# A change to a kernel

A Trainium2 kernel in raw Bass. Each change is traced through the code before it is run; then its result is given, and at the end why.

## The inputs

From the reference program:

~~~python
D_MODEL = 1024
BATCH = 1
SEQ = 512
DEPTH = 1
GRID_W = 64
N_Q_HEADS = 16
N_KV_HEADS = 4
HEAD_DIM = 64
ROPE_THETA = 10000.0
Q_BLOCK = 128
SSD_EXPAND = 2
D_INNER = SSD_EXPAND * D_MODEL
SSD_HEAD_DIM = 64
N_SSD_HEADS = D_INNER // SSD_HEAD_DIM
N_SSD_GROUPS = 4
D_STATE = 128
D_CONV = 5
CHUNK = 128
D_FF = 4 * D_MODEL
EPS = 1e-6
ATTN_Q_DIM = N_Q_HEADS * HEAD_DIM
ATTN_KV_DIM = N_KV_HEADS * HEAD_DIM
CONV_DIM = D_INNER + 2 * N_SSD_GROUPS * D_STATE
D_IN_PROJ = ATTN_Q_DIM + 2 * ATTN_KV_DIM + CONV_DIM + D_INNER + 2 * N_SSD_HEADS + 2 * D_MODEL
DEPTH_2 = 2
N_A = max(1, DEPTH_2 // 2)
N_B = DEPTH_2 - N_A
D_RNN = 1280
RNN_BLOCKS = 10
RNN_BW = D_RNN // RNN_BLOCKS
CONV_WIDTH = 4
LRU_C = 8.0
N_HEADS = 8
QK_NOPE = 128
QK_ROPE = 64
V_DIM = 128
KV_RANK = 256
Q_RANK = 384
ATTN_SCALE = (QK_NOPE + QK_ROPE) ** -0.5
_drawn_inputs = setup_inputs
def setup_inputs(seed=0):
    out = dict(first_inputs(seed))
    for name, value in second_inputs(seed + 1).items():
        if name != "x":
            out[name + "_2"] = value
    return out
def setup_inputs(seed=0):
    import zlib
    import numpy as np
    out = dict(_drawn_inputs(seed))
    spreads = {}
    factors = {'norm1_w': 8.0,
     'norm2_w': 5.822,
     'q_norm_w': 8.0,
     'k_norm_w': 8.0,
     'conv_b': 8.0,
     'ssd_D': 8.0,
     'ssd_norm_w': 8.0,
     'norm_a_2': 4.027,
     'b_rg_2': 8.0,
     'b_ig_2': 8.0,
     'norm_kv_2': 8.0,
     'kv_norm_2': 8.0,
     'norm_b_2': 8.0,
     'q_norm_2': 8.0,
     'final_norm_2': 2.839}
    for name, (base, spread) in spreads.items():
        noise = np.random.default_rng([zlib.crc32(name.encode()), seed]).standard_normal(out[name].shape)
        drawn = base * np.exp(spread * noise) if base else spread * noise
        out[name] = __import__('jax').numpy.asarray(drawn.astype(out[name].dtype))
    for name, factor in factors.items():
        out[name] = (out[name] * factor).astype(out[name].dtype)
    return out
~~~

## The kernel

This version passes the check below. Parts that the changes do not touch are left out, as marked.

~~~python
from contextlib import ExitStack
import concourse.bass as bass
from concourse import mybir
F32 = mybir.dt.float32
F32R = mybir.dt.float32r
BF16 = mybir.dt.bfloat16
ALU = mybir.AluOpType
ACT = mybir.ActivationFunctionType
AX = mybir.AxisListType.X
P = 128
D_MODEL, SEQ = 1024, 512
N_Q, N_KV, HD = 16, 4, 64
# ... lines 13 to 19 left out
KT = D_MODEL // P
NCH = SEQ // P
PAIRS = D_INNER // P
PPG = PAIRS // N_GROUPS
# ... lines 24 to 27 left out
RT = D_RNN // P
# ... lines 29 to 35 left out
SLAB = BPS * P
RAW_RING, RING = 4, 7
# ... lines 38 to 80 left out
def plan():
# ... lines 82 to 132 left out
    for part in range(2):
        for m in range(KT):
            tile(("oa", part, m), RNN_HALF)
# ... lines 136 to 159 left out
TILES, ORDER, N_SLABS = plan()
# ... lines 161 to 175 left out
CONV_AT = {n: q for q, n in enumerate(CONV)}
NORMS = ([("n1", KT), ("ssd", PAIRS)] + [(name, 1) for name in QK] + [("n2", KT), ("na", KT), ("nkv", KT), ("ckv", CKT), ("cq", CQT), ("fin", KT)])
NORM_AT, STAT_AT, _n = {}, {}, 0
for _j, (_name, _w) in enumerate(NORMS):
    NORM_AT[_name], STAT_AT[_name] = _j, (_n, _w)
    _n += _w
TOKEN_NORMS = [name for name, _ in NORMS if name not in QK_AT]
ROOT_AT = {name: j for j, name in enumerate(TOKEN_NORMS)}
POOLED = {"ssd": PAIRS - 1, "n2": KT - 2, "na": KT - 1, "nkv": KT - 1, "fin": KT - 2}
POOL_AT, SUM_AT, SQ_USED, _p, _s = {}, {}, [], 0, 0
for _name, _w in NORMS:
    POOL_AT[_name] = _p
    for _k in range(_w):
        if _name == "n1":
# ... lines 190 to 192 left out
            _p += _k > 0
            SQ_USED.append(("pool", max(_p, POOL_AT[_name] + 1)))
        else:
            _s += 1
            SQ_USED.append(("pe", _s))
    SUM_AT[_name] = _s
ADA_W = 2 * D_MODEL
ADA_G = 3
# ... lines 201 to 206 stand in the diff
LAST_IN_BANK0 = [n for n in TILES if BANK_OF[n][0] == 0 and n in QK_AT or n == ("ga", N_EARLY - 2) and BANK_OF[n][0] == 0][-1]
LAST_TILE = {}
for _name in TILES:
    _, _at, _b = TILES[_name]
    for _s in range(_at // BPS, (_at + _b - 1) // BPS + 1):
        LAST_TILE[_s] = TILES[_name][0]
class Steps:
    def __init__(self, eng, sem):
# ... lines 215 to 218 left out
    def settle(self):
        self.eng.wait_ge(self.sem, self.n)
def build(nc, d):
    with ExitStack() as ctx:
        stack = [ctx]
        def sb(name, shape, dt=F32):
            return stack[-1].enter_context(nc.sbuf_tensor(name, shape, dt))
        def sem(name):
            return ctx.enter_context(nc.semaphore(name))
# ... lines 228 to 233 left out
        raw = [sb(f"w_raw{b}", [P, SLAB]) for b in range(RAW_RING)]
        whi = [sb(f"w_hi{b}", [P, SLAB], F32R) for b in range(RING)]
        wlo = [sb(f"w_lo{b}", [P, SLAB], F32R) for b in range(RING)]
        xF = sb("x_stream", [P, KT, SEQ])
        aH, aL = sb("a_hi", [P, KT, SEQ], F32R), sb("a_lo", [P, KT, SEQ], F32R)
# ... lines 239 to 247 left out
        std, rstd, rs_ssd = sb("std", [P, SEQ]), sb("rstd", [P, SEQ]), sb("rstd_ssd", [P, SEQ])
        roots = sb("roots_by_token", [P, NCH * len(TOKEN_NORMS)])
        ident, trif, trib, ones, blk64 = (cst[:, i * P:(i + 1) * P] for i in range(5))
        identb, mask_kq, mask_qk = (cstb[:, i * P:(i + 1) * P] for i in range(3))
        def col(name, i=0, n=1):
            a = PCOL[name][0] + i
            return prm[:, a:a + n]
        modc, gain1, gain2 = small[:, 0:48], small[:, 48:56], small[:, 56:64]
        csl, cth, eps = small[:, 64:72], small[:, 72:80], small[:, 80:81]
# ... lines 257 to 260 left out
        with Arena():
            ga_early = sb("gates_early", [P, N_EARLY, SEQ])
            with Arena():
                piece = [sb(f"ada_piece{b}", [P, 2, HALF_W]) for b in range(KT)]
# ... lines 265 to 293 left out
            with Arena():
                cH, cL = sb("c_hi", [P, KT, SEQ], F32R), sb("c_lo", [P, KT, SEQ], F32R)
                piece2 = [sb(f"ada2_piece{b}", [P, ADA_W]) for b in range(2)]
                acc2 = [sb(f"ada2_acc{b}", [P, ADA_W]) for b in range(2)]
# ... lines 298 to 308 left out
        with Arena():
            rope2 = (rs_ssd, rstd)
            turned_q = std
# ... lines 312 to 316 left out
            knH, knL, qnH, qnL = ([sb(f"{n}{b}", [P, SEQ], F32R) for b in range(2)]
                                  for n in ("knope_hi", "knope_lo", "qnope_hi", "qnope_lo"))
            vm = sb("v_tok", [P, NCH, VHEADS, V_DIM])
            rstd_kv, gate_x3, den_sum = (sb(n, [P, SEQ]) for n in ("rstd_kv", "gate_third", "prob_sum"))
            G = [t[4], t[5], gate_x3]
            PT2 = sb("probs2", [P, NCH, SEQ])
            ckf = PT2[:, 0:CQT, :]
        bank = [ctx.enter_context(nc.psum_tensor(f"bank{i}", [P, SEQ], F32)) for i in range(8)]
        PST = bank[2]
# ... lines 326 to 333 stand in the diff
        s_in, s_x, s_rope, s_x2, s_out = sem("inputs_in"), [sem(f"x_in{b}") for b in range(2)], sem("rope_in"), sem("x_again"), sem("out_done")
        w_in = [sem(f"slab_in{b}") for b in range(RAW_RING)]
        hi_done, lo_done = sem("slab_hi"), sem("slab_lo")
        gemm_done = sem("tile_done")
        evac = [sem(f"tile_evacuated{b}") for b in range(8)]
        v_step, a_step = sem("vector_step"), sem("scalar_step")
        vec_prep = sem("vector_prep")
        ada_in, ada2_in = ([sem(f"{n}{b}") for b in range(w)] for n, w in (("ada_in", KT), ("ada2_in", 2)))
        ada_acc, ada_red, mod_ready = sem("ada_added"), sem("ada_reduced"), sem("mod_ready")
        c_th, c_ready = sem("silu_c"), sem("silu_c_ready")
        mod_sum, mod_kept, mod_turned, mod1_ready = (sem(n) for n in ("mod1_rows", "mod1_rows_kept", "mod1_turned", "mod1_ready"))
        n1_added = sem("n1_squares_added")
        sq_ready, stat_mm, std_ready, rstd_ready = sem("square"), sem("square_summed"), sem("std"), sem("rstd")
        rows_ready, rows_kept, qk_std, qk_inv = sem("rstd_rows"), sem("rstd_rows_kept"), sem("qk_std"), sem("qk_rstd")
        sq_added = sem("squares_added")
        nfull = sem("normed")
        hiA, hiB, hiC, hiY, hiK, hiX = (sem(f"hi_{n}") for n in "ABCYKX")
        rdyA, rdyB, rdyC, rdyY, rdyK, rdyX = (sem(f"ready_{n}") for n in "ABCYKX")
# ... lines 352 to 385 left out
        def wait_tile(eng, name):
            eng.wait_ge(gemm_done, TILES[name][0] + 1)
# ... lines 388 to 390 left out
        def gb(name):
            return bank[BANK_OF[name][0]]
# ... lines 393 to 398 left out
        block = ctx.enter_context(nc.Block())
        @block.sync
        def _(sp):
            for n, dst in (("prm", prm), ("cst", cst), ("cstb", cstb), ("tb", tbc)):
                src = d[n].partition_broadcast(P) if n == "tb" else d[n]
                sp.dma_start(dst[:, :], src).then_inc(s_in, 16)
            for half in range(2):
                k = slice(half * KT // 2, (half + 1) * KT // 2)
# ... lines 407 to 413 stand in the diff
                for b in range(RAW_RING):
                    sp.wait_ge(lo_done, s0 + (b - RAW_RING + 1))
                    sp.dma_start(raw[b][:, :], d["ws"][bass.ds(s0 + b, 1)].rearrange("o p n -> (o p) n"))\
                        .then_inc(w_in[b], 16)
            for s in range(whole, N_SLABS):
                sp.wait_ge(lo_done, s - RAW_RING + 1)
                sp.dma_start(raw[s % RAW_RING][:, :], d["ws"][s]).then_inc(w_in[s % RAW_RING], 16)
            for m in range(KT):
                sp.wait_ge(fin_ready, m + 1)
                sp.dma_start(d["out"][m], xF[:, m, :]).then_inc(s_out, 16)
            sp.wait_ge(s_out, 16 * KT)
        @block.gpsimd
        def _(pool):
            def fill_attention():
                parts = [(vv[:, :, :, HD:HD + 1], 1.0)]
                parts += [(r32(kH[g][HD:HD + 1, :]), 1.0) for g in range(N_KV)]
                for n, (part, value) in enumerate(parts):
                    nc.gpsimd.memset(part, value).then_inc(fills, 1)
                    pool.wait_ge(fills, n + 1)
            def add_square(norm, k):
                n, step = STAT_AT[norm][0] + k, POOL_AT[norm] + k - 1
                pool.wait_ge(sq_ready, n + 1)
                if k == 1:
                    at = list(POOLED).index(norm)
                    pool.wait_ge(stat_mm, SUM_AT[list(POOLED)[at - 1] if at else "n1"])
# ... lines 439 to 461 left out
            for h in range(N_HEADS):
                last = ("gh", h + 2) if h + 2 < N_HEADS else ("qn", min(h + 1, N_HEADS - 1))
                at = (TILES[last][1] + TILES[last][2] - 1) // BPS + (1 if h + 2 < N_HEADS else RAW_RING)
# ... lines 465 to 473 left out
            def mask_exponents(i):
                for dd in range(2):
                    half, sign = Dm[:, 2 * dd:2 * dd + 2, :].rearrange("p r (c l) -> p (r c) l", c=NCH), 1 - 2 * dd
                    pool.wait_ge(raw_exp, 2 * i + dd + 1)
                    nc.gpsimd.affine_select(half, half, pattern=[[0, 2 * NCH], [sign, P]], compare_op=ALU.is_ge, fill=-1e30,
# ... lines 479 to 485 left out
            def low(n, done):
                b = n % RING
                pool.wait_ge(hi_done, done)
                nc.gpsimd.tensor_tensor(wlo[b][:, :], raw[n % RAW_RING][:, :], r32(whi[b][:, :]), ALU.subtract)\
# ... lines 490 to 516 left out
        def _(act):
# ... lines 518 to 520 left out
            def hi_upto(s):
                while state["hi"] <= min(s, N_SLABS - 1):
                    n = state["hi"]
                    act.wait_ge(w_in[n % RAW_RING], 16 * (n // RAW_RING + 1))
                    if n >= RING:
                        act.wait_ge(gemm_done, LAST_TILE.get(n - RING, 0) + 1)
                    A(whi[n % RING][:, :], raw[n % RAW_RING][:, :], ACT.Copy).then_inc(hi_done, 1)
                    state["hi"] += 1
            def tile_in(name):
                hi_upto(slab_of(name) + AHEAD)
# ... lines 531 to 537 left out
            def root(norm, scale):
                act.wait_ge(stat_mm, SUM_AT[norm])
                A(by_token(norm), PST[:, 0:NCH], ACT.Sqrt, bias=eps, scale=scale).then_inc(std_ready, 1)
            def keep_rows(norm, out):
                act.wait_ge(rows_ready, ROOT_AT[norm] + 1)
                A(out[:, :], PST[:, :], ACT.Copy).then_inc(rows_kept, 1)
            act.wait_ge(s_in, 64)
            act.wait_ge(vec_prep, 1)
            A(cth, col("c", 0, KT), ACT.Tanh, scale=0.5).then_inc(c_th, 1)
            for k in range(KT):
                if k % (KT // 2) == 0:
# ... lines 549 to 565 stand in the diff
                tile_in(name)
                wait_evac(act, name)
                if q >= 2:
                    act.wait_ge(conv_done, q - 1)
                A(t[2 + q % 2][:, :], t[q % 2][:, :], ACT.Tanh).then_inc(conv_th, 1)
            def gate_early(name):
                tile_in(name)
                inc_evac(A(ga_early[:, name[1], :], gb(name)[:, :], ACT.Tanh, scale=0.5), name)
            def z_act(i):
# ... lines 575 to 579 left out
            inc_evac(A(dtF, gb(("dt",))[0:R2, :], ACT.Copy), ("dt",))
# ... lines 581 to 586 left out
            hi_upto(slab_of(("C", 0)) + AHEAD)
# ... lines 588 to 590 left out
            A(csF, YP[0:R2, :], ACT.Copy).then_inc(cs_sb, 1)
# ... lines 592 to 605 left out
            def gated_high(i):
                act.wait_ge(yz_ready, i + 1)
                A(bH[:, i % KT, :], t_yz[i % 2], ACT.Copy, scale=w05[:, i:i + 1]).then_inc(hiB, 1)
                square("ssd", i, t_yz[i % 2], 0.5)
            for i in range(PAIRS):
                g = i // PPG
                if i % PPG == 0:
                    act.wait_ge(bt_done, g + 1)
                    A(BT[:, :, :], STB[:, :], ACT.Copy).then_inc(bt_ev, 1)
# ... lines 615 to 618 left out
                if between(i):
                    hi_upto(slab_of(between(i)[0]) + AHEAD)
                if i == 0:
                    act.wait_ge(lncs_ready, 1)
                for r in range(4):
                    h = (r // 2) * N_SSD + 2 * i + r % 2
                    for c in range(NCH):
                        w = slice(c * P, (c + 1) * P)
                        ins = A(Dm[:, r, w], csB[:, r, w], ACT.Identity, bias=lnCs[:, c, h:h + 1])
# ... lines 628 to 630 left out
                A(XS[2][:, :, :], XT[:, :], ACT.Copy).then_inc(x_kept, 1)
# ... lines 632 to 640 left out
                for name in between(i):
# ... lines 642 to 645 left out
                    elif name[0] == "so":
                        hi_upto(slab_of(name) + AHEAD)
# ... lines 648 to 651 left out
            hi_upto(slab_of(("so", N_GROUPS - 1, KT - 1)) + AHEAD)
# ... lines 653 to 656 left out
            def qk_copy(name):
# ... lines 658 to 662 left out
                inc_evac(A(t[j % 2][:, :], gb(name)[:, :], ACT.Copy, scale=col(name[0] + "n")), name)
            def qk_root(name):
# ... lines 665 to 671 left out
                A(out[:, :], PST[:, :], ACT.Sqrt, bias=eps).then_inc(qk_std, 1)
            def max_row(h):
                act.wait_ge(rows_done, h + 1)
                A(qL[h % Q_RING][HD:HD + 1, :], ROW[0:1, :], ACT.Copy, scale=-1.0).then_inc(row_ready, 1)
# ... lines 676 to 695 left out
            def round_pair(u):
                act.wait_ge(turned, u + 1)
                A(bH[:, u, :], OT[:, :], ACT.Copy).then_inc(hiB, 1)
# ... lines 699 to 714 left out
            def ada2_load(p):
                if p >= KT + 2:
                    act.wait_ge(ada_acc, p - KT - 1)
                act.dma_start(piece2[p % 2][:, :], d["ada"][p]).then_inc(ada2_in[p % 2], 16)
# ... lines 719 to 722 left out
            for m in range(KT):
# ... lines 724 to 732 left out
                A(cH[:, m, :], t[4 + m % 2][:, :], ACT.Copy, scale=0.5).then_inc(hiC, 1)
# ... lines 734 to 737 left out
            act.dma_start(xF[:, :, :], d["x"]).then_inc(s_x2, 16)
# ... lines 739 to 743 left out
            for k in range(KT):
                act.wait_ge(nfull, KT + k + 1)
                A(aH[:, k, :], t[k % 2][:, :], ACT.Identity, bias=modc[:, 3 * KT + k:3 * KT + k + 1]).then_inc(hiA, 1)
            for f in range(FQ):
# ... lines 748 to 755 left out
                for m in range(KT):
                    hi_upto(slab_of(("m2", f, m)) + AHEAD)
                    if f == FQ - 1:
                        wait_evac(act, ("m2", f, m))
                        A(aH[:, m, :], xF[:, m, :], ACT.Copy, scale=col("na", m)).then_inc(hiA, 1)
# ... lines 761 to 764 left out
            def conv_first(n):
# ... lines 766 to 769 left out
                A(xacc[n % XB][:, :], gb(("xb", n))[:, :], ACT.Identity, scale=col("cw2", 3 * RT + n),
                  bias=col("cb2", n)).then_inc(c20, 1)
            def conv_hi(n):
# ... lines 773 to 775 left out
                A(xH[n % XB][:, :], xacc[n % XB][:, :], ACT.Copy).then_inc(hiX, 1)
            def gates(n):
# ... lines 778 to 786 left out
                inc_evac(A(t[4 + n % 2][:, :], gb(("ig", n))[:, :], ACT.Tanh, scale=0.5,
                           bias=hbr[:, RT + n:RT + n + 1]), ("ig", n))
                wait_evac(act, ("rg", n))
                A(t2[:, n, :], t[2][:, :], ACT.Tanh, scale=nsp[:, n:n + 1], bias=nsp[:, n:n + 1]).then_inc(t2_done, 1)
                if n:
                    act.wait_ge(am1_done, n)
                A(t[3][:, :], t[2][:, :], ACT.Exp, scale=nsp2[:, n:n + 1], bias=nsp2[:, n:n + 1]).then_inc(a_exp, 1)
            def roots(first, count):
# ... lines 795 to 803 left out
                for n in range(first, first + count):
                    A(t2[:, n, :], t2[:, n, :], ACT.Identity, bias=ones[:, 0:1]).then_inc(a_full, 1)
# ... lines 806 to 811 left out
            def gate_hi(n):
                act.wait_ge(y2_ready, n + 1)
                dst, ev = (bH[:, n, :], hiB) if n < KT else (yH[n - KT][:, :], hiY)
                A(dst, yF[:, :], ACT.Copy, scale=0.5).then_inc(ev, 1)
# ... lines 816 to 838 left out
            for m in range(KT):
                hi_upto(slab_of(("oa", 1, m)) + AHEAD)
                wait_evac(act, ("oa", 1, m))
                A(aH[:, m, :], xF[:, m, :], ACT.Copy, scale=col("nkv", m)).then_inc(hiA, 1)
# ... lines 843 to 845 left out
            for part in range(2):
                act.dma_start(rope2[part][:, :], d["rope2"][part]).then_inc(rope2_in, 16)
            hi_upto(slab_of(("ck", 0)) + AHEAD)
            for k in range(KT):
# ... lines 850 to 853 left out
                A(bH[:, k, :], xF[:, k, :], ACT.Copy, scale=col("nb", k)).then_inc(hiB, 1)
# ... lines 855 to 866 left out
            for i in range(CKT):
                act.wait_ge(ck_x, i + 1)
                A(ckH[:, i, :], t[i % 2][:, :], ACT.Copy).then_inc(hiK, 1)
# ... lines 870 to 883 left out
            def key_hi(h):
                tile_in(("kn", h))
                A(knH[h % 2][:, :], gb(("kn", h))[:, :], ACT.Copy).then_inc(kn_hi, 1)
            def query_hi(h):
                tile_in(("qn", h))
                A(qnH[h % 2][:, :], gb(("qn", h))[:, :], ACT.Copy).then_inc(qn_hi, 1)
            def max_row2(h):
                act.wait_ge(rows2, h + 1)
                A(qrL[h % 2][QK_ROPE:QK_ROPE + 1, :], M[0][0:1, :], ACT.Copy, scale=-1.0).then_inc(row2, 1)
            def round_head(h):
                act.wait_ge(yb, h + 1)
                A(aH[:, h, :], t[2][:, :], ACT.Copy, scale=0.5).then_inc(hiA, 1)
            for i in range(CQT):
                act.wait_ge(ck_x, CKT + i + 1)
                A(cqH[:, i, :], t[i % 2][:, :], ACT.Copy).then_inc(hiK, 1)
# ... lines 899 to 927 left out
            for m in range(KT):
                hi_upto(slab_of(("ob", m)) + AHEAD)
                wait_evac(act, ("ob", m))
                square("fin", m, xF[:, m, :])
            root("fin", 1.0 / D_MODEL)
        @block.tensor
        def _(pe):
            mm = nc.tensor.matmul
# ... lines 936 to 941 left out
            def weights(name):
                _, at, blocks = TILES[name]
                for n in range(at, at + blocks):
                    if n == at or n % BPS == 0:
                        pe.wait_ge(lo_done, n // BPS + 1)
                    yield n // BPS % RING, (n % BPS) * P
            def split_mm(out, lh, ll, rh, rl, first, last):
                mm(out, lh, rh, start=first, stop=False)
                mm(out, lh, rl, start=False, stop=False)
                return mm(out, ll, rh, start=False, stop=last)
            def feature_tile(name, hi, lo, ready=None, mid=None):
                start(name)
                blocks = TILES[name][2]
                for k, (b, o) in enumerate(weights(name)):
                    if ready:
                        pe.wait_ge(*(ready(k) if callable(ready) else (ready[0], ready[1] + k + 1)))
                    ins = split_mm(gb(name)[:, :], whi[b][:, o:o + P], wlo[b][:, o:o + P], hi(k), lo(k), k == 0,
                                   k == blocks - 1)
                    if mid and k == blocks // 2 - 1:
                        mid()
                ins.then_inc(gemm_done, 1)
            def tile_pair(names, hi, lo, ready):
# ... lines 964 to 966 left out
                for k, parts in enumerate(zip(*(weights(name) for name in names))):
                    pe.wait_ge(*ready(k))
                    for name, (b, o) in zip(names, parts):
                        ins = split_mm(gb(name)[:, :], whi[b][:, o:o + P], wlo[b][:, o:o + P], hi(k), lo(k), k == 0,
                                       k == blocks - 1)
                        if k == blocks - 1:
                            ins.then_inc(gemm_done, 1)
            def in_a(k):
                return aH[:, k, :]
            def in_a_lo(k):
                return aL[:, k, :]
# ... lines 978 to 981 left out
            def sum_squares(src, first, last):
                for c in range(NCH):
                    ins = mm(PST[:, c:c + 1], src[:, c * P:(c + 1) * P], ones[:, 0:1], start=(first and c == 0),
# ... lines 985 to 996 left out
            def qk_stat(name):
# ... lines 998 to 1003 left out
                mm(PST[:, :], blk64, sq[n % 2][:, :], start=True, stop=True).then_inc(stat_mm, 1)
            def rows(norm):
                pe.wait_ge(rstd_ready, ROOT_AT[norm] + 1)
                r = by_token(norm)
                for c in range(NCH):
                    ins = nc.tensor.transpose(PST[:, c * P:(c + 1) * P], r[:, c:c + 1].broadcast_to([P, P]), ident)
                ins.then_inc(rows_ready, 1)
            def ada_reduce(src, j):
                pe.wait_ge(ada_acc, KT * j)
                if j > 1:
                    pe.wait_ge(mod_ready, j - 1)
# ... lines 1015 to 1050 stand in the diff
            ins.then_inc(dt_turned, 1)
            feature_tile(("B", 0), in_a, in_a_lo)
            feature_tile(("C", 0), in_a, in_a_lo)
            pe.wait_ge(a_ready, 1)
            for c in range(NCH):
                for dd, tri in ((0, trif), (1, trib)):
                    r = slice(dd * N_SSD, (dd + 1) * N_SSD)
                    mm(STB[:, c * R2 + dd * N_SSD:c * R2 + (dd + 1) * N_SSD], tri, aT[:, c, r], start=True, stop=True)
                    mm(YP[r, c * P:(c + 1) * P], aT[:, c, r], tri, start=True, stop=True)
                ins = mm(STF[:, c * R2:(c + 1) * R2], ones, aT[:, c, :], start=True, stop=True)
            ins.then_inc(cs_done, 1)
            feature_tile(("xs", 0), in_a, in_a_lo)
            feature_tile(("z", 0), in_a, in_a_lo)
            pe.wait_ge(decb, 1)
            pe.wait_ge(tot_e, 1)
            def mixer_tile(name, mid=None):
                if name[0] != "so":
                    feature_tile(name, in_a, in_a_lo)
                    return
                half = name[1] % 2 * PPG
                feature_tile(name, lambda k: bH[:, half + k, :], lambda k: bL[:, half + k, :], (rdyB, PPG * name[1]), mid)
            for i in range(PAIRS):
# ... lines 1073 to 1077 left out
                for c in range(NCH):
                    ins = nc.tensor.transpose(XT[:, c * P:(c + 1) * P], xsF[i % 2][:, c * P:(c + 1) * P], ident)
                ins.then_inc(xt_done, 1)
                if pg == 0:
# ... lines 1082 to 1085 left out
                    for c in range(NCH):
                        ins = nc.tensor.transpose(STB[:, c * P:(c + 1) * P], BF[g % 2][:, c * P:(c + 1) * P], ident)
                    ins.then_inc(bt_done, 1)
                    for c in range(NCH):
                        w = slice(c * P, (c + 1) * P)
                        ins = mm(STF[:, w], BF[g % 2][:, w], CF[g % 2][:, w], start=True, stop=True)
# ... lines 1092 to 1101 left out
                for c in range(NCH - 1):
                    mm(STF[:, c * P:(c + 1) * P], BT[:, c, :], XS[0][:, c, :], start=True, stop=True)
                    ins = mm(STB[:, c * P:(c + 1) * P], BT[:, c + 1, :], XS[1][:, c + 1, :], start=True, stop=True)
# ... lines 1105 to 1113 left out
                halves = [slice(hh * HD, (hh + 1) * HD) for hh in range(2)]
                for c in range(NCH):
                    w = slice(c * P, (c + 1) * P)
                    for hh, hp in enumerate(halves):
                        mm(YP[hp, w], XS[2][:, c, hp], Dm[:, hh, w], start=True, stop=False)
                    if c:
                        for hh, hp in enumerate(halves):
                            ins = mm(YP[hp, w], prev[:, 0, c - 1, hp], Ex[:, hh, w], start=False, stop=(c == NCH - 1))
                    if c < NCH - 1:
                        for hh, hp in enumerate(halves):
                            ins = mm(YP[hp, w], prev[:, 1, c, hp], Ex[:, 2 + hh, w], start=False, stop=True)
                ins.then_inc(y_done, 1)
            pe.wait_ge(nfull, KT)
# ... lines 1127 to 1129 left out
            def value_tiles():
                blk = list(weights(("v", 0)))
                for c in range(NCH):
                    start(("v", c))
                    for k in range(KT):
                        b, o = blk[KVT * k]
                        ins = split_mm(gb(("v", c))[:, 0:W2], aH[:, k, c * P:(c + 1) * P], aL[:, k, c * P:(c + 1) * P],
                                       whi[b][:, o:o + W2], wlo[b][:, o:o + W2], k == 0, k == KT - 1)
                    ins.then_inc(gemm_done, 1)
# ... lines 1139 to 1156 left out
            def scores(h, c):
# ... lines 1158 to 1166 left out
                mm(S[n % 2][:, :], kH[g][:, w], qL[b][:, :], start=False, stop=True).then_inc(qk_done, 1)
# ... lines 1168 to 1248 left out
            for kind, n in RNN_STEPS:
# ... lines 1250 to 1252 left out
                elif (kind, n) == ("xb", 0):
                    pe.wait_ge(nfull, 2 * KT)
# ... lines 1255 to 1285 left out
            def values_tiles(g):
                w4 = VHEADS * V_DIM
                blk = list(weights(("vh", g, 0)))
                for c in range(NCH):
# ... lines 1290 to 1296 left out
                    ins.then_inc(gemm_done, 1)
# ... lines 1298 to 1305 left out
            def scores_for_max2(h, i):
# ... lines 1307 to 1323 left out
                mm(M[i % 2][:, w], identb, mask_qk, start=False, stop=True).then_inc(mxd2, 1)
# ... lines 1325 to 1329 left out
            def scores2(h):
                b = h % 2
                pe.wait_ge(row2, h + 1)
                for c in range(NCH):
# ... lines 1334 to 1341 left out
                    mm(S[n % 2][:, w], identb, mask_kq, start=False, stop=True).then_inc(qk2, 1)
            def values2(h, c):
# ... lines 1344 to 1347 left out
                mm(OP[:, q], vm[:, c, h % VHEADS, :], PT2[:, c, q], start=(c == 0), stop=(c == NCH - 1)).then_inc(pv2, 1)
            def denominator(h):
# ... lines 1350 to 1353 left out
                mm(DEN[:, P:SEQ], ones, den_sum[:, P:SEQ], start=True, stop=True).then_inc(den_done, 1)
# ... lines 1355 to 1360 left out
            feature_tile(("gh", 1), in_b, in_b_lo)
# ... lines 1362 to 1366 left out
            for h in range(N_HEADS):
                scores2(h)
                if h + 1 < N_HEADS:
# ... lines 1370 to 1373 left out
                    if h + 2 < N_HEADS:
                        feature_tile(("gh", h + 2), in_b, in_b_lo)
# ... lines 1376 to 1386 left out
            tile_pair((("ob", 0), ("ob", 1)), in_a, in_a_lo, lambda k: (rdyA, 4 * KT + k + 1))
            for m in range(2, KT):
                feature_tile(("ob", m), in_a, in_a_lo)
# ... lines 1390 to 1393 left out
        def _(ve):
# ... lines 1395 to 1399 left out
            v(V.tensor_scalar(w05, col("ssdn", 0, PAIRS), 0.5, None, ALU.mult))
            V.tensor_scalar(hbr, prm[:, PCOL["brg"][0]:PCOL["brg"][0] + 2 * RT], 0.5, None, ALU.mult).then_inc(vec_prep, 1)
            V.scalar_tensor_tensor(lt[:, 0:RT], col("lam", 0, RT), -1.0, col("lam", 0, RT), ALU.mult, ALU.min)\
                .then_inc(lam_e, 1)
            ve.wait_ge(c_th, 1)
            v(V.tensor_scalar(csl, cth, 0.5, 0.5, ALU.mult, ALU.add))
            v.settle()
            V.tensor_tensor(csl, csl, col("c", 0, KT), ALU.mult).then_inc(c_ready, 1)
            ve.wait_ge(c_ready, 1)
            def ada_add(p, into):
# ... lines 1410 to 1412 left out
                if k == 0:
                    V.tensor_scalar(into[:, :], src[:, :], csl[:, 0:1], None, ALU.mult).then_inc(ada_acc, 1)
                else:
                    ve.wait_ge(ada_acc, p - KT)
                    V.scalar_tensor_tensor(into[:, :], src[:, :], csl[:, k:k + 1], into[:, :], ALU.mult,
                                           ALU.add).then_inc(ada_acc, 1)
            def ada_finish(j):
                ve.wait_ge(ada_red, j)
                w = slice(2 * KT * j, 2 * KT * (j + 1))
                V.tensor_tensor(modc[:, w], ADA[:, 0:2 * KT], col("bada", 2 * KT * j, 2 * KT), ALU.add)\
# ... lines 1423 to 1427 left out
            def wait_rows(norm):
                ve.wait_ge(rows_ready, ROOT_AT[norm] + 1)
            def norm_split(n0, gain, hi, lo, hi_sem, hi0, rdy, shift=None):
# ... lines 1431 to 1438 left out
                for k in range(KT):
# ... lines 1440 to 1442 left out
                    V.scalar_tensor_tensor(t[k % 2][:, :], xF[:, k, :], gain(k), PST[:, :], ALU.mult, ALU.mult)\
                        .then_inc(nfull, 1)
# ... lines 1445 to 1447 left out
            def gain_low(norm, k, lo, hi, hi_sem, hi0, rdy):
                ve.wait_ge(hi_sem, hi0 + k + 1)
                V.scalar_tensor_tensor(lo[:, k, :], xF[:, k, :], col(norm, k), r32(hi[:, k, :]), ALU.mult, ALU.subtract)\
                    .then_inc(rdy, 1)
            for k in range(1, KT):
                ve.wait_ge(sq_ready, k + 1)
                if k > 1:
                    ve.wait_ge(n1_added, k - 1)
# ... lines 1456 to 1481 stand in the diff
                v(V.reciprocal(p, p))
                v.settle()
                v(V.scalar_tensor_tensor(z, e, 2.0, p, ALU.mult, ALU.mult))
                v.settle()
                v(V.scalar_tensor_tensor(z2, z, 0.25, z, ALU.mult, ALU.mult))
                v.settle()
                v(V.tensor_scalar(p, z2, 1.0 / (2 * LOG_TERMS + 1), None, ALU.mult))
                v.settle()
                for k in range(LOG_TERMS - 1, 0, -1):
                    v(V.scalar_tensor_tensor(p, p, 1.0 / (2 * k + 1), z2, ALU.add, ALU.mult))
                    v.settle()
                v(V.scalar_tensor_tensor(p, p, 1.0, z, ALU.add, ALU.mult))
                v.settle()
            def conv_taps(name):
# ... lines 1496 to 1501 left out
                v.settle()
                for n, j in enumerate((0, 1, 3, 4)):
                    sh = j - 2
                    o = slice(max(0, -sh), SEQ - max(0, sh))
                    s = slice(max(0, sh), SEQ + min(0, sh))
                    ins = V.scalar_tensor_tensor(out[:, o], src[:, s], cwh[:, j * 24 + i:j * 24 + i + 1], out[:, o],
                                                 ALU.mult, ALU.add)
                    if n < 3:
                        v(ins)
                        v.settle()
# ... lines 1512 to 1526 left out
            bias = tbc[:, None, 0:R2].broadcast_to([P, NCH, R2])
            v(V.tensor_tensor(dtT[:, :, :], psum, bias, ALU.add))
            v.settle()
# ... lines 1530 to 1533 left out
            v.settle()
            V.tensor_scalar(lnT[:, :, :], dtT[:, :, :], 1e-37, None, ALU.max).then_inc(dt_floor, 1)
            ve.wait_ge(sp_e, 2)
            V.scalar_tensor_tensor(aT[:, :, :], dtT[:, :, :], -1.0, tbc[:, None, R2:2 * R2].broadcast_to([P, NCH, R2]),
# ... lines 1538 to 1543 left out
            v.settle()
# ... lines 1545 to 1552 left out
            v.settle()
            conv_silu(("xs", 0))
            z_gate(0)
            def so_evac(name):
                _, g, m = name
                wait_tile(ve, name)
                if g == 0:
                    inc_evac(V.tensor_copy(xF[:, m, :], gb(name)[:, :]), name)
                else:
                    inc_evac(V.tensor_tensor(xF[:, m, :], xF[:, m, :], gb(name)[:, :], ALU.add), name)
# ... lines 1563 to 1567 left out
            for i in range(PAIRS):
# ... lines 1569 to 1573 left out
                for n, (buf, tab, dd) in enumerate(((XS[0], wS, 0), (XS[1], wS, 1))):
                    h0 = dd * N_SSD + 2 * i
                    ins = V.tensor_tensor(buf[:, :, :].rearrange("p c (h d) -> p c h d", h=2), xt,
                                          tab[:, :, h0:h0 + 2, None].broadcast_to([P, NCH, 2, HD]), ALU.mult)
# ... lines 1578 to 1630 left out
                V.scalar_tensor_tensor(yz, yz, col("ssdD", i), YP[:, :], ALU.mult, ALU.add).then_inc(y_ev, 1)
# ... lines 1632 to 1644 left out
            def qk_inverse(name):
                ve.wait_ge(qk_std, QK_AT[name] + 1)
                V.reciprocal(rstd[:, :], std[:, :]).then_inc(qk_inv, 1)
# ... lines 1648 to 1683 left out
            def share(h):
# ... lines 1685 to 1693 left out
                V.tensor_tensor(out, o[:, :, 0:HD], inv[:, :, None].broadcast_to([P, NCH, HD]), ALU.mult).then_inc(o_ev, 1)
# ... lines 1695 to 1738 left out
            for m in range(KT):
# ... lines 1740 to 1754 left out
                V.tensor_tensor(out[:, :], out[:, :], xF[:, m, :], ALU.add).then_inc(mrg, 1)
# ... lines 1756 to 1804 left out
            ve.wait_ge(rdyA, 3 * KT)
# ... lines 1806 to 2002 left out
            def split_head(h):
                ve.wait_ge(hiA, 4 * KT + h + 1)
                V.scalar_tensor_tensor(aL[:, h, :], t[2][:, :], 0.5, r32(aH[:, h, :]), ALU.mult, ALU.subtract)\
                    .then_inc(rdyA, 1)
                ve.wait_ge(rdyA, 4 * KT + h + 1)
# ... lines 2008 to 2015 left out
            for h in range(N_HEADS):
# ... lines 2017 to 2031 left out
                v.settle()
# ... lines 2033 to 2041 left out
            for m in range(KT):
                V.scalar_tensor_tensor(xF[:, m, :], xF[:, m, :], col("fin", m), PST[:, :], ALU.mult, ALU.mult)\
                    .then_inc(fin_ready, 1)
def kernel(x, c, w_ada, b_ada, norm1_w, norm2_w, w_in, q_norm_w, k_norm_w, conv_w, conv_b, A_log, dt_bias, ssd_D,
# ... lines 2046 to 2049 left out
    import numpy as np
    import concourse.bacc as bacc
    from concourse.bass_utils import run_bass_kernel_spmd
    f32 = np.float32
    def arr(a):
        return np.asarray(a, f32)
    w_in, w_in_b, w_in_a = arr(w_in)[0], arr(w_in_b_2)[0], arr(w_in_a_2)[0]
    w_so, w_wa, w_wo = arr(w_ssd_out)[0], arr(w_attn_out)[0], arr(w_o)[0]
    w_m1, w_m2, w_oa, w_ob = arr(w_mlp1)[0], arr(w_mlp2)[0], arr(w_out_a_2)[0], arr(w_out_b_2)[0]
    w_rg, w_ig, w_dkv = arr(w_rg_2)[0], arr(w_ig_2)[0], arr(w_dkv_2)
    w_uk, w_uv, w_uq = arr(w_uk_2), arr(w_uv_2), arr(w_uq_2)[0]
# ... lines 2061 to 2072 left out
    turn_order = np.arange(QK_ROPE).reshape(2, 2, HR // 2).transpose(1, 0, 2).ravel()
    def matrix(name):
        kind, i = name[0], name[1] if len(name) > 1 else 0
        return {
            "dt": lambda: np.pad(cols(w_in, o_dt, 0, 2 * N_SSD), ((0, 0), (0, P - 2 * N_SSD))), "B": lambda: cols(w_in, o_B, i),
            "C": lambda: cols(w_in, o_C, i), "xs": lambda: cols(w_in, o_xs, i), "z": lambda: cols(w_in, o_z, i),
            "so": lambda: cols(w_so[PPG * P * i:PPG * P * (i + 1)], 0, name[2]),
            "k": lambda: cols(w_in, o_k, i), "v": lambda: cols(w_in, o_v, 0, N_KV * HD), "q": lambda: cols(w_in, 0, i),
            "ga": lambda: cols(w_in, o_ga, i), "gs": lambda: cols(w_in, o_gs, i), "wa": lambda: cols(w_wa, 0, i),
# ... lines 2082 to 2085 left out
            "kr": lambda: np.pad(w_dkv[:, KV_RANK:][:, turn_order], ((0, 0), (0, P - QK_ROPE))), "cq": lambda: cols(w_in_b, 0, i),
            "qr": lambda: np.concatenate([w_uq[:, h, QK_NOPE:][:, turn_order] for h in (2 * i, 2 * i + 1)], axis=1), "kn": lambda: w_uk[:, i],
            "qn": lambda: w_uq[:, i, :QK_NOPE], "vh": lambda: w_uv[:, VHEADS * i:VHEADS * (i + 1)].reshape(KV_RANK, VHEADS * V_DIM), "gh": lambda: cols(w_in_b, Q_RANK, i),
            "ob": lambda: cols(w_ob, 0, i)}[kind]()
    stream = np.zeros((P, N_SLABS * SLAB), f32)
    at = 0
    for name, blocks in ORDER:
        if name != "pad":
            w = matrix(name)
            stream[:, at:at + blocks * P] = w.reshape(-1, P, w.shape[1]).transpose(1, 0, 2).reshape(P, -1)
        at += blocks * P
    stream = np.ascontiguousarray(stream.reshape(P, N_SLABS, SLAB).transpose(1, 0, 2))
    def feat(a):
        return arr(a).reshape(-1, P).T
    vectors = {
        "norm1": feat(norm1_w), "norm2": feat(norm2_w), "qn": feat(np.tile(arr(q_norm_w).ravel(), P // HD)),
        "kn": feat(np.tile(arr(k_norm_w).ravel(), P // HD)), "cw": feat(conv_w), "cb": feat(conv_b),
        "ssdD": feat(np.repeat(arr(ssd_D).ravel(), HD)), "ssdn": feat(ssd_norm_w), "na": feat(norm_a_2),
        "cw2": feat(conv_w_2), "cb2": feat(conv_b_2), "brg": feat(b_rg_2), "big": feat(b_ig_2),
        "lam": feat(lru_lambda_2), "nkv": feat(norm_kv_2), "kvn": feat(kv_norm_2), "nb": feat(norm_b_2),
        "qn2": feat(q_norm_2), "fin": feat(final_norm_2), "bada": feat(b_ada), "c": feat(c)}
    prm = np.ascontiguousarray(np.concatenate([vectors[n] for n, _ in _PRM], axis=1))
    r, s = np.arange(P)[:, None], np.arange(P)[None, :]
    blk = (r // HD == s // HD) / HD
    cst = np.concatenate([r == s, r <= s, r >= s, np.ones((P, P)), blk], axis=1).astype(f32)
    cstb = np.concatenate([r == s, np.where(s >= r, 0.0, -1e30), np.where(s <= r, 0.0, -1e30)], axis=1)
    cstb = cstb.astype(ml_dtypes.bfloat16)
    tok = np.arange(SEQ, dtype=f32)
    dim = np.arange(P) % HD
    half = HD // 2
    freq = 10000.0 ** (-2.0 * (dim % half % (half // 2)) / half)
    pos = np.where((dim < half)[:, None], tok[None] // 64, tok[None] % 64)
    ang = (pos.astype(f32) * freq[:, None].astype(f32)).astype(np.float64)
    sign = np.where(dim % half < half // 2, -1.0, 1.0)[:, None]
    rope1 = np.ascontiguousarray(np.stack([np.cos(ang), sign * np.sin(ang)], axis=1).astype(f32))
    dim = np.tile(turn_order, P // QK_ROPE)
    freq = 10000.0 ** (-2.0 * (dim % HR) / QK_ROPE)
# ... lines 2123 to 2134 stand in the diff
         for n, a in inputs.items()}
    d["cs"] = nc.dram_tensor("cs_scratch", (2 * N_SSD, SEQ), F32, kind="Internal").ap()
    d["out"] = nc.dram_tensor("out", (KT, P, SEQ), F32, kind="ExternalOutput").ap()
    build(nc, d)
    res = run_bass_kernel_spmd(nc, [inputs], core_ids=[0])
    out = np.asarray(res.results[0]["out"]).reshape(D_MODEL, SEQ)
    return np.ascontiguousarray(out.T)[None]
~~~

## The check

Each version is built for the chip and then run in the instruction-level simulator with its race detector on. The run must end, and the outputs must be finite and agree with the reference within bounds. A version can fail by a data race, a semaphore race, a deadlock, NaN or inf, wrong values, a read of memory that it has not written, or a refusal by the build. The simulator fills memory that was never written with NaN and refuses most reads of bytes that still belong to an earlier tile.

## Change 1, to the kernel above

~~~diff
--- before.py
+++ after.py
@@ -201,6 +201,9 @@
 HALF_W = ADA_W // 2
 ROW_GROUPS = 4
 ROW_W = HALF_W // ROW_GROUPS
+PART_W = HALF_W // 4
+PART_KT = PART_W // P
+N_PARTS = 4
 SWAP = [i ^ 16 for i in range(32)]
 def slab_of(name):
     return TILES[name][1] // BPS
@@ -326,8 +329,11 @@
         XT, STF, STB, YP = bank[3:7]
         M, S, OP, DEN = bank[3:5], bank[5:7], bank[7], bank[4]
         ADA = bank[7]
-        MOD_ROWS, MOD_TURNED = bank[3:5], (bank[7], bank[6])
-        mod_rows = std[:, :].rearrange("p (h n) -> p h n", h=2)
+        SCALE_ROWS, SCALE_TURNED = bank[3], bank[7]
+        SHIFT_ROWS, SHIFT_TURNED = bank[4:6], (bank[6], bank[7])
+        scale_rows = std[:, 0:ROW_W]
+        shift_rows = [std[:, (q + 2) % 4 * P:((q + 2) % 4 + 1) * P] for q in range(N_PARTS)]
+        shift_turned = [SHIFT_TURNED[q % 2][:, (2 * (q % 2) + q // 2) * P:(2 * (q % 2) + q // 2 + 1) * P] for q in range(N_PARTS)]
         ROW, OQ, OT = bank[0], (bank[7], bank[1]), bank[2]
         zth = [t[4][:, :], t[5][:, :]]
         t_yz = [xsF[0][:, :], xsF[1][:, :]]
@@ -407,7 +413,9 @@
                 sp.dma_start(xF[:, k, :], d["x"][:, k, :]).then_inc(s_x[half], 16)
             for p in range(KT):
                 sp.dma_start(piece[p][:, :, :], d["ada"][p].rearrange("p (k n) -> p k n", k=2)).then_inc(ada_in[p], 16)
-            for s in range(RAW_RING):
+                if p == KT // 2:
+                    sp.dma_start(raw[0][:, :], d["ws"][0]).then_inc(w_in[0], 16)
+            for s in range(1, RAW_RING):
                 sp.dma_start(raw[s][:, :], d["ws"][s]).then_inc(w_in[s], 16)
             whole = (N_SLABS - RAW_RING + 1) // RAW_RING * RAW_RING
             with sp.Fori(RAW_RING, whole, RAW_RING) as s0:
@@ -549,17 +557,28 @@
                     act.wait_ge(s_x[k // (KT // 2)], 16)
                 square("n1", k, xF[:, k, :])
             root("n1", 1.0 / D_MODEL)
-            def keep_mod_rows(half):
-                act.wait_ge(mod_sum, half + 1)
-                A(mod_rows[:, half, :], MOD_ROWS[half][:, 0:ROW_W], ACT.Copy).then_inc(mod_kept, 1)
+            def keep_mod_rows(n):
+                act.wait_ge(mod_sum, n + 1)
+                if n == 0:
+                    ins = A(scale_rows, SCALE_ROWS[:, 0:ROW_W], ACT.Copy)
+                else:
+                    if n == 3:
+                        act.wait_ge(mod_turned, 1)
+                    ins = A(shift_rows[n - 1], SHIFT_ROWS[(n - 1) % 2][:, 0:P], ACT.Copy)
+                ins.then_inc(mod_kept, 1)
             keep_mod_rows(0)
+            keep_mod_rows(1)
             hi_upto(0)
-            keep_mod_rows(1)
-            hi_upto(1)
-            act.wait_ge(mod1_ready, 2)
-            for k in range(KT):
-                act.wait_ge(nfull, k + 1)
-                A(aH[:, k, :], xF[:, k, :], ACT.Identity, bias=modc[:, k:k + 1]).then_inc(hiA, 1)
+            keep_mod_rows(2)
+            for q in range(N_PARTS):
+                act.wait_ge(mod1_ready, q + 2)
+                for k in range(q * PART_KT, (q + 1) * PART_KT):
+                    act.wait_ge(nfull, k + 1)
+                    A(aH[:, k, :], xF[:, k, :], ACT.Identity, bias=modc[:, k:k + 1]).then_inc(hiA, 1)
+                if q + 3 <= N_PARTS:
+                    keep_mod_rows(q + 3)
+                if q + 3 == N_PARTS:
+                    hi_upto(1)
             hi_upto(2)
             def conv_act(name):
                 q = CONV_AT[name]
@@ -1015,36 +1034,68 @@
                 for b in range(ADA_W // P):
                     ins = mm(ADA[:, b:b + 1], src[:, b * P:(b + 1) * P], ones[:, 0:1], start=True, stop=True)
                 ins.then_inc(ada_red, 1)
-            def mod_piece(p):
-                half, q = p // (KT // 2), p % (KT // 2)
+            def scale_piece(p):
                 pe.wait_ge(ada_in[p], 16)
                 for kk in range(2):
-                    k = 2 * q + kk
+                    k = 2 * p + kk
                     for j in range(ROW_GROUPS):
                         r = slice(j * P // ROW_GROUPS, (j + 1) * P // ROW_GROUPS)
-                        ins = mm(MOD_ROWS[half][r, 0:ROW_W], csl[:, k:k + 1].broadcast_to([P, P // ROW_GROUPS]),
+                        ins = mm(SCALE_ROWS[r, 0:ROW_W], csl[:, k:k + 1].broadcast_to([P, P // ROW_GROUPS]),
                                  piece[p][:, kk, j * ROW_W:(j + 1) * ROW_W], start=(k == 0), stop=(k == KT - 1))
-                if q == KT // 2 - 1:
+                if p == KT // 2 - 1:
                     ins.then_inc(mod_sum, 1)
-            def turn_mod_rows(half):
-                pe.wait_ge(mod_kept, half + 1)
+            def shift_part(q):
+                p = KT // 2 + q
+                pe.wait_ge(ada_in[p], 16)
+                if q >= 2:
+                    pe.wait_ge(mod_kept, q)
+                part = piece[p][:, :, :].rearrange("p h (k n) -> p (h k) n", n=PART_W)
+                for k in range(KT):
+                    for j in range(PART_KT):
+                        r = slice(j * P // PART_KT, (j + 1) * P // PART_KT)
+                        ins = mm(SHIFT_ROWS[q % 2][r, 0:P], csl[:, k:k + 1].broadcast_to([P, P // PART_KT]),
+                                 part[:, k, j * P:(j + 1) * P], start=(k == 0), stop=(k == KT - 1))
+                ins.then_inc(mod_sum, 1)
+            def turn_scale():
+                pe.wait_ge(mod_kept, 1)
                 for b in range(ROW_W // P):
-                    ins = nc.tensor.transpose(MOD_TURNED[half][:, b * P:(b + 1) * P], mod_rows[:, half, b * P:(b + 1) * P], ident)
+                    ins = nc.tensor.transpose(SCALE_TURNED[:, b * P:(b + 1) * P], scale_rows[:, b * P:(b + 1) * P], ident)
                 ins.then_inc(mod_turned, 1)
+            def turn_shift(q):
+                pe.wait_ge(mod_kept, q + 2)
+                if q:
+                    pe.wait_ge(mod1_ready, q)
+                nc.tensor.transpose(shift_turned[q], shift_rows[q], ident).then_inc(mod_turned, 1)
             pe.wait_ge(s_in, 64)
             pe.wait_ge(c_ready, 1)
-            mod_piece(0)
+            scale_piece(0)
             pe.wait_ge(n1_added, KT - 1)
             sum_squares(sq_sum, True, True).then_inc(stat_mm, 1)
-            mod_piece(1)
+            scale_piece(1)
             rows("n1")
-            mod_piece(2)
-            mod_piece(3)
-            turn_mod_rows(0)
-            for p in range(KT // 2, KT):
-                mod_piece(p)
-            turn_mod_rows(1)
-            feature_tile(("dt",), in_a, in_a_lo, (rdyA, 0))
+            scale_piece(2)
+            scale_piece(3)
+            turn_scale()
+            dt_blocks = enumerate(weights(("dt",)))
+            def dt_products(count):
+                for _ in range(count):
+                    k, (b, o) = next(dt_blocks)
+                    pe.wait_ge(rdyA, k + 1)
+                    ins = split_mm(gb(("dt",))[:, :], whi[b][:, o:o + P], wlo[b][:, o:o + P], in_a(k), in_a_lo(k), k == 0,
+                                   k == KT - 1)
+                return ins
+            shift_part(0)
+            turn_shift(0)
+            shift_part(1)
+            turn_shift(1)
+            dt_products(1)
+            shift_part(2)
+            dt_products(1)
+            turn_shift(2)
+            shift_part(3)
+            dt_products(1)
+            turn_shift(3)
+            dt_products(KT - 3).then_inc(gemm_done, 1)
             wait_evac(pe, ("dt",))
             for c in range(NCH):
                 ins = nc.tensor.transpose(XT[:, c * R2:(c + 1) * R2], dtF[:, c * P:(c + 1) * P], ident[0:R2, 0:R2])
@@ -1456,26 +1507,42 @@
                 V.tensor_tensor(sq_sum[:, :], (sq_sum if k > 1 else sq[0])[:, :], sq[k % 2][:, :], ALU.add)\
                     .then_inc(n1_added, 1)
             inverse("n1")
-            def first_mod(half):
-                ve.wait_ge(mod_turned, half + 1)
-                w = (1 - half) * KT
-                turned_rows = MOD_TURNED[half][:, 0:ROW_W].rearrange("p (b j r) -> p j b r", j=ROW_GROUPS, r=P // ROW_GROUPS)[:, :, :, 0]
-                V.tensor_tensor(modc[:, w:w + KT].rearrange("p (j b) -> p j b", j=ROW_GROUPS), turned_rows,
-                                col("bada", w, KT).rearrange("p (j b) -> p j b", j=ROW_GROUPS), ALU.add).then_inc(mod1_ready, 1)
-                ve.wait_ge(mod1_ready, half + 1)
-            first_mod(0)
-            v(V.scalar_tensor_tensor(gain1, modc[:, KT:2 * KT], 1.0, col("norm1", 0, KT), ALU.add, ALU.mult))
-            v.settle()
-            wait_rows("n1")
-            for k in range(KT):
+            def scale_finish():
+                ve.wait_ge(mod_turned, 1)
+                turned_rows = SCALE_TURNED[:, 0:ROW_W].rearrange("p (b j r) -> p j b r", j=ROW_GROUPS, r=P // ROW_GROUPS)[:, :, :, 0]
+                V.tensor_tensor(modc[:, KT:2 * KT].rearrange("p (j b) -> p j b", j=ROW_GROUPS), turned_rows,
+                                col("bada", KT, KT).rearrange("p (j b) -> p j b", j=ROW_GROUPS), ALU.add).then_inc(mod1_ready, 1)
+                ve.wait_ge(mod1_ready, 1)
+            def shift_finish(q):
+                ve.wait_ge(mod_turned, q + 2)
+                w = slice(q * PART_KT, (q + 1) * PART_KT)
+                turned_rows = shift_turned[q].rearrange("p (j r) -> p j r", j=PART_KT)[:, :, 0]
+                V.tensor_tensor(modc[:, w], turned_rows, col("bada", q * PART_KT, PART_KT), ALU.add).then_inc(mod1_ready, 1)
+                ve.wait_ge(mod1_ready, q + 2)
+            def scale_rows_of_x(k):
                 V.scalar_tensor_tensor(xF[:, k, :], xF[:, k, :], gain1[:, k:k + 1], PST[:, :], ALU.mult, ALU.mult)\
                     .then_inc(nfull, 1)
-            first_mod(1)
-            for k in range(KT):
+            def low_a(k):
                 ve.wait_ge(nfull, k + 1)
                 ve.wait_ge(hiA, k + 1)
                 V.scalar_tensor_tensor(aL[:, k, :], xF[:, k, :], modc[:, k:k + 1], r32(aH[:, k, :]), ALU.add, ALU.subtract)\
                     .then_inc(rdyA, 1)
+            scale_finish()
+            v(V.scalar_tensor_tensor(gain1, modc[:, KT:2 * KT], 1.0, col("norm1", 0, KT), ALU.add, ALU.mult))
+            v.settle()
+            wait_rows("n1")
+            for k in range(KT // 2):
+                scale_rows_of_x(k)
+            shift_finish(0)
+            for k in range(KT // 2, KT):
+                scale_rows_of_x(k)
+                if k == KT // 2 + 1:
+                    low_a(0)
+                    low_a(1)
+            for q in range(1, N_PARTS):
+                shift_finish(q)
+                for k in range(q * PART_KT, (q + 1) * PART_KT):
+                    low_a(k)
             def log1p(e, z, z2, p):
                 v(V.tensor_scalar(p, e, 2.0, None, ALU.add))
                 v.settle()
@@ -2123,12 +2190,14 @@
     ang = (tok[None] * freq[:, None].astype(f32)).astype(f32).astype(np.float64)
     sign = np.where(dim < HR, 1.0, -1.0)[:, None]
     rope2 = np.ascontiguousarray(np.stack([np.cos(ang), sign * np.sin(ang)]).astype(f32))
-    first_mod = arr(w_ada)[0][:, :ADA_W].reshape(KT // 2, 2, P, 2, HALF_W).transpose(3, 0, 2, 1, 4)[::-1]
+    first_mod = arr(w_ada)[0][:, :ADA_W]
+    scale_pieces = first_mod[:, HALF_W:].reshape(KT // 2, 2, P, HALF_W).transpose(0, 2, 1, 3).reshape(KT // 2, P, ADA_W)
+    shift_pieces = first_mod[:, :HALF_W].reshape(KT, P, N_PARTS, PART_W).transpose(2, 1, 0, 3).reshape(N_PARTS, P, ADA_W)
     later_mods = arr(w_ada)[0][:, ADA_W:].reshape(KT, P, ADA_G - 1, ADA_W).transpose(2, 0, 1, 3)
     inputs = {
         "prm": prm, "cst": cst, "cstb": cstb, "ws": stream, "rope1": rope1, "rope2": rope2,
         "tb": np.ascontiguousarray(np.concatenate([arr(dt_bias).ravel(), arr(A_log).ravel()])),
-        "ada": np.ascontiguousarray(np.concatenate([first_mod.reshape(KT, P, ADA_W), later_mods.reshape(-1, P, ADA_W)])),
+        "ada": np.ascontiguousarray(np.concatenate([scale_pieces, shift_pieces, later_mods.reshape(-1, P, ADA_W)])),
         "x": np.ascontiguousarray(arr(x)[0].T.reshape(KT, P, SEQ).transpose(1, 0, 2))}
     nc = bacc.Bacc("TRN2", target_bir_lowering=False, num_devices=1, dynamic_dma_scratch_size=1024)
     d = {n: nc.dram_tensor(n, a.shape, BF16 if a.dtype != f32 else F32, kind="ExternalInput").ap()
~~~

### Trace

1. Hunks in order.
- Constants: adds `PART_W` = 1024//4 = 256, `PART_KT` = 2, `N_PARTS` = 4. `HALF_W` is 1024 and `ROW_W` is 256.
- PSUM names: `SCALE_ROWS` bank 3, `SCALE_TURNED` bank 7, `SHIFT_ROWS` banks 4 and 5, `SHIFT_TURNED` banks 6 and 7; slices of `std`.
- SP: `raw[0]` load moves between ada pieces 4 and 5; the rest is `range(1, RAW_RING)`.
- ScalarE: five row copies (`mod_kept`), `aH` written in four parts on `mod1_ready`.
- TensorE: `scale_piece`, `shift_part`, `turn_scale`, `turn_shift`, and the dt tile cut into `dt_products`.
- VectorE: `scale_finish`, `shift_finish`, `low_a`, interleaved.
- Host: `ada` packing of the first eight pieces.

2. Slices with numbers. `(q+2)%4` puts `shift_rows` at columns 256, 384, 0 and 128 of `std` for q=0..3; `scale_rows` is 0:256. So q=2 and q=3 overwrite the scale rows. `shift_turned` lies at bank 6 column 0, bank 7 column 256, bank 6 column 128, bank 7 column 384. `SCALE_TURNED` takes 0:256 of bank 7. All stay within 512 columns.

3. Host packing against the matmuls. Scale piece p holds [P, 2, 1024] for contraction tiles 2p and 2p+1, and `k = 2 * p + kk` reads `csl[:, k]`: a match. Shift piece q is `transpose(2, 1, 0, 3)` → [P, 8, 256]. The view "p h (k n) -> p (h k) n" with n=256 merges strides 1024 (count 2) and 256 (count 4), which is one uniform stride, so `part[:, k, j*128:...]` is tile k, shift columns 256q+128j onward. The piece total is 4+4+16, as before. Values enter correctly.

4. Does the shift part's PSUM group accumulate properly? `r` is 0:64 for j=0 and 64:128 for j=1; the stationary operand is `csl` broadcast to 64 columns. Start flags fall at k=0 for each j. The Trainium skill's PSUM page says `first_mm` clears a bank's bits only on the quadrants written. j=0 owns quadrants 0 and 1, j=1 owns 2 and 3, so j=1's start leaves j=0's partial sum alone. Start partitions 0 and 64 are column-tile positions.

5. Unpacking. The transpose gives out[n, partition]; "(j r)" with j=2 and index 0 takes columns 0 and 64, which carry shift columns 256q+n and 256q+128+n. They go to `modc[:, 2q:2q+2]` with `col("bada", 2q, 2)`. The add has one PSUM input. The scale path keeps its former formula with w=KT. Correct.

6. `std` reuse: can ScalarE overwrite scale rows before they are turned? n=3 (q=2) has `act.wait_ge(mod_turned, 1)`; `turn_scale` increments that on its last transpose. n=4 follows on the same in-order queue, behind the same wait. `turn_shift(q)` needs `mod_kept >= q+2`, and copy n=q+1 makes exactly that count. Closed.

7. Row banks. `mod_sum`: scale 1, shift q makes q+2; copy n waits n+1 = q+2. `shift_part(2)` rewrites bank 4 after `mod_kept >= 2`, meaning q=0 was copied. `shift_part(3)` rewrites bank 5 after `mod_kept >= 3`, q=1 copied. No shared bank is open to both.

8. Turned banks, where a collision would be a PSUM error. `turn_shift(1)` writes bank 7 beside the scale result that VectorE reads; it waits `mod1_ready >= 1`, which `scale_finish` raises on that read. `turn_shift(2)` in bank 6 waits for 2, raised by `shift_finish(0)`. `turn_shift(3)` in bank 7 waits for 3, raised by `shift_finish(1)`. `turn_shift(0)` is the first use of bank 6. VectorE waits `mod_turned >= q+2`, and the turns count 1, 2, 3, 4, 5. Closed by `if q: pe.wait_ge(mod1_ready, q)`.

9. Can the three queues lock? TensorE after `turn_scale`: shift 0, turn 0 (copy 1), shift 1, turn 1 (copy 2, after `hi_upto(0)`, which needs only `w_in[0]`). The first `dt_products(1)` needs `rdyA` 1: `low_a(0)` needs `hiA` 1, which needs `mod1_ready` 2 from turn 0, already issued. It also needs `lo_done` 1, from slab 0.
Then comes shift 2. The second dt product needs `low_a(1)`, placed beside `low_a(0)`, with `hiA` 2 in the same part. `turn_shift(2)` needs copy 3, which ScalarE issues after part 0 on `mod_sum` 4, already made by shift 2.
Shift 3 precedes the third product, which needs `rdyA` 3: `shift_finish(1)` (turn 1 done), then `hiA` 3 after copy 3. `turn_shift(3)` needs copy 4 on `mod_sum` 5, made by shift 3. The last five products need parts 2 and 3, whose turns precede them.
`hi_upto(1)` follows copy 4, which depends on nothing later than shift 3. No cycle.

10. VectorE order: scales 0-3, `shift_finish(0)`, scales 4 and 5, low 0 and 1, scales 6 and 7, then parts 1, 2 and 3. `low_a` waits `nfull >= k+1` and `hiA >= k+1`; both go up in k order, and `rdyA` also comes in order 0..7. `shift_finish` ends with its own `mod1_ready` wait, so `modc` is not read stale by the next instruction. `gain1` is settled before use.

11. The dt tile. The generator yields 1+1+1+5 = 8 blocks; start is at k=0, stop at k=7, and `gemm_done` rises once. `start(("dt",))` is no longer called; its body and dt's bank number are left out. dt is the first tile the printed TensorE program runs, so no earlier tile needs evacuating. An open dt group would suffer only if its bank were one of 4 to 7; `BANK_OF` is not printed, so this stays open.

12. Users downstream. XT reuses bank 3 after copy 0. Banks 4 and 5 are next written after `turn_shift(3)` saw `mod_kept` 5. Banks 6 and 7 are last read by shifts 2 and 3; TensorE then waits `rdyA` 8, which VectorE raises after waiting on `mod1_ready` 5. Pieces are last read before the dt tile ends. Left-out lines could hold old `mod_sum` or `mod1_ready` thresholds guarding the arena; none is printed.

13. SP: `raw[0]` loads once with `w_in[0]` raised by 16, and slabs 1 to 3 follow, so the ring counts are unchanged.

14. Weighing: no fault follows from the printed lines. The riskiest access is `turn_shift(3)` into bank 7, closed by the `mod1_ready` wait; the overwrite of `scale_rows` is closed by `act.wait_ge(mod_turned, 1)`. The remaining doubt is dt's bank and unseen waits. The forecast is a pass.

Verdict before the run: it passes the check (chance of passing: 84 in 100).

### Result

The version passed the check. It also gave the right result on a Trainium2 chip.

## Why change 1 passed

A near version failed with a data race:

~~~text
PsumBankConflict: PSUM bank conflict (core 0): PE WRITE(bank7) and the earlier DVE READ(bank7) both use PSUM bank 7, partitions 0-31, and nothing orders them: the earlier instruction is DVE instruction #16 and engine PE is only synchronized with DVE instructions through #15.
Prior Instruction I-14260 : DVE TensorTensor wait:S[mod1_turned]>=1 out=[dt.float32@small_set+8:[[320, 128], [1, 8]]] in=[dt.float32@bank7_set:[[512, 128], [32, 4], [128, 2]], dt.float32@params_set+319:[[367, 128], [1, 8]]] op=AluOpType.add  update:S[mod1_ready]++1
[cut]
~~~

From that version to this one:

~~~diff
--- before.py
+++ after.py
@@ -1064,4 +1064,6 @@
             def turn_shift(q):
                 pe.wait_ge(mod_kept, q + 2)
+                if q:
+                    pe.wait_ge(mod1_ready, q)
                 nc.tensor.transpose(shift_turned[q], shift_rows[q], ident).then_inc(mod_turned, 1)
             pe.wait_ge(s_in, 64)
~~~

The easiest place to break was `turn_shift(1)`. It writes columns 256 to 383 of bank 7, while `scale_finish` on VectorE reads eight columns among 0 to 255 of that bank. Both follow `turn_scale`, and `pe.wait_ge(mod_kept, q + 2)` orders TensorE only behind ScalarE's copy. Disjoint columns do not help: the Trainium skill's PSUM page puts a collision at bank and 32-partition quadrant, and the message applies the same rule.

The line that holds is `pe.wait_ge(mod1_ready, q)`. At q=1 it waits for 1, which the add in `scale_finish` raises on completing its read.

The near version lacks only this wait. Its message names a DVE `TensorTensor` waiting `S[mod1_turned]>=1` and reading bank 7 as `[32, 4], [128, 2]`, which is the view in `scale_finish`, with PE synchronized only through #15, one instruction short. The PE instruction is cut off, so `turn_shift(1)` is likely rather than named. The other write to bank 7 supports this: `turn_shift(3)` follows a dt product that waited `rdyA` 3, and `low_a(2)` raises that after `shift_finish(1)` has finished reading, so it is ordered even without the new line.

The trace in hindsight. Step 8 decided it: it pairs `turn_shift(1)` with the scale result and closes the pair by `mod1_ready >= 1`. Its other counts, 2 from `shift_finish(0)` and 3 from `shift_finish(1)`, recount correctly.

Step 14 is false in "The riskiest access is `turn_shift(3)` into bank 7, closed by the `mod1_ready` wait". The right index is 1: before `turn_shift(3)` TensorE has already waited `rdyA` 3, which comes after `shift_finish(1)`'s read, and before `turn_shift(2)` it has waited `rdyA` 2. Only `turn_shift(1)` depends on the added line.

Step 11 left dt's bank open and step 12 the unprinted thresholds; both rested on left-out lines. The pass settles them for this version.

To carry over. When a step split into parts writes results to different columns of a PSUM bank that VectorE is still reading, check, part by part, that TensorE waits on a semaphore raised by that read or after that read has finished. A wait on another engine's copy does not order the two unless that engine had waited for the read before the copy.
